# A change to a kernel

A Trainium2 kernel in raw Bass. Each change is traced through the code before it is run; then its result is given, and at the end why.

## The inputs

From the reference program:

~~~python
D_MODEL = 1024
BATCH = 1
SEQ = 512
DEPTH = 1
CHUNK = 64
HEAD_DIM = 64
D_MIX = D_MODEL
LRU_WIDTH = D_MIX // 2
LRU_BLOCKS = LRU_WIDTH // HEAD_DIM
LRU_BLOCK_DIM = LRU_WIDTH // LRU_BLOCKS
CONV_WIDTH = 4
LRU_C = 8.0
SWA_HEADS = D_MIX // 4 // HEAD_DIM
SWA_KV_HEADS = max(SWA_HEADS // 2, 1)
SWA_GROUP = SWA_HEADS // SWA_KV_HEADS
SWA_WIDTH = SWA_HEADS * HEAD_DIM
WINDOW = 128
SWA_NW = WINDOW // CHUNK
SB_HEADS = D_MIX // 4 // HEAD_DIM
SB_WIDTH = SB_HEADS * HEAD_DIM
SB_BLOCK = 128
SPLIT_SIZES = (LRU_WIDTH, LRU_WIDTH, SWA_WIDTH, SWA_KV_HEADS * HEAD_DIM, SWA_KV_HEADS * HEAD_DIM, SB_WIDTH, SB_WIDTH, SB_WIDTH)
PROJ_WIDTH = sum(SPLIT_SIZES)
NUM_BUCKETS = 32
MAX_DISTANCE = 128
N_EXPERTS = 32
TOP_K = 4
D_EXPERT = D_MODEL
SWIGLU_ALPHA = 1.702
SWIGLU_LIMIT = 7.0
MOE_BLOCK = 256
DN_ALPHA = (2 * DEPTH) ** 0.25
DN_BETA = (8 * DEPTH) ** -0.25
LN_EPS = 1e-5
RMS_EPS = 1e-6
kernel_name = 'hybrid_lru_swa_stickbreak_moe_deepnorm'
def setup_inputs(seed: int = 0) -> dict:
    key = jax.random.key(seed)
    k = jax.random.split(key, 32)
    L, D = DEPTH, D_MODEL
    def nrm(i, shape, scale):
        return scale * jax.random.normal(k[i], shape, jnp.float32)
    u = jax.random.uniform(k[31], (L, LRU_WIDTH), jnp.float32, 0.9, 0.999)
    a0 = u ** (1.0 / LRU_C)
    lru_lambda = jnp.log(a0) - jnp.log1p(-a0)
    return {
        'x': nrm(0, (BATCH, SEQ, D), 1.0),
        'ln_in_g': 1.0 + nrm(1, (D,), 0.02),
        'ln_in_b': nrm(2, (D,), 0.02),
        'rel_bias': nrm(3, (NUM_BUCKETS, SWA_HEADS), 0.5),
        'w_in': nrm(4, (L, D, PROJ_WIDTH), D ** -0.5),
        'b_in': nrm(5, (L, PROJ_WIDTH), 0.01),
        'conv_w': nrm(6, (L, CONV_WIDTH, LRU_WIDTH), CONV_WIDTH ** -0.5),
        'conv_b': nrm(7, (L, LRU_WIDTH), 0.01),
        'w_rg_a': nrm(8, (L, LRU_BLOCKS, LRU_BLOCK_DIM, LRU_BLOCK_DIM), LRU_BLOCK_DIM ** -0.5),
        'b_rg_a': nrm(9, (L, LRU_WIDTH), 0.01),
        'w_rg_x': nrm(10, (L, LRU_BLOCKS, LRU_BLOCK_DIM, LRU_BLOCK_DIM), LRU_BLOCK_DIM ** -0.5),
        'b_rg_x': nrm(11, (L, LRU_WIDTH), 0.01),
        'lru_lambda': lru_lambda,
        'sinks': nrm(12, (L, SWA_HEADS), 0.5),
        'grp_gain': 1.0 + nrm(13, (L, D_MIX), 0.02),
        'w_out': nrm(14, (L, D_MIX, D), DN_BETA * D_MIX ** -0.5),
        'b_out': nrm(15, (L, D), 0.01),
        'ln1_g': 1.0 + nrm(16, (L, D), 0.02),
        'ln1_b': nrm(17, (L, D), 0.02),
        'w_router': nrm(18, (L, D, N_EXPERTS), D ** -0.5),
        'b_router': nrm(19, (L, N_EXPERTS), 0.01),
        'w_exp_in': nrm(20, (L, N_EXPERTS, D, 2 * D_EXPERT), D ** -0.5),
        'b_exp_in': nrm(21, (L, N_EXPERTS, 2 * D_EXPERT), 0.01),
        'w_exp_out': nrm(22, (L, N_EXPERTS, D_EXPERT, D), DN_BETA * D_EXPERT ** -0.5),
        'b_exp_out': nrm(23, (L, N_EXPERTS, D), 0.01),
        'ln2_g': 1.0 + nrm(24, (L, D), 0.02),
        'ln2_b': nrm(25, (L, D), 0.02),
    }
def setup_inputs(seed=0):
    import zlib
    import numpy as np
    out = dict(_drawn_inputs(seed))
    spreads = {}
    factors = {'b_rg_a': 24.066,
     'b_rg_x': 8.0,
     'sinks': 7.746,
     'grp_gain': 3.163,
     'b_out': 3.976,
     'b_router': 3.049,
     'b_exp_in': 8.0,
     'b_exp_out': 8.0,
     'ln2_g': 8.094,
     'ln2_b': 7.99}
    for name, (base, spread) in spreads.items():
        noise = np.random.default_rng([zlib.crc32(name.encode()), seed]).standard_normal(out[name].shape)
        drawn = base * np.exp(spread * noise) if base else spread * noise
        out[name] = jnp.asarray(drawn.astype(out[name].dtype))
    for name, factor in factors.items():
        out[name] = (out[name] * factor).astype(out[name].dtype)
    return out
~~~

## The kernel

This version passes the check below. Parts that the changes do not touch are left out, as marked.

~~~python
import math
from contextlib import ExitStack
import concourse.bass as bass
import numpy as np
from concourse import mybir
F32 = mybir.dt.float32
F32R = mybir.dt.float32r
BF16 = mybir.dt.bfloat16
I32 = mybir.dt.int32
ALU = mybir.AluOpType
ACT = mybir.ActivationFunctionType
AX = mybir.AxisListType
P = 128
# ... lines 14 to 19 left out
NCH = SEQ // CHUNK
BKT = 32
NREL = 192
E = 32
TOPK = 4
F = 1024
# ... lines 26 to 55 left out
IN_JOBS = [("x0", "x1"), ("x2", "x3"), ("bq0", "bq1"), ("bk0", "bk1"), ("bv0", "bv1"), ("sq0", "sq1"),
           ("sk", "sv"), ("g0", "g1"), ("g2", "g3")]
# ... lines 58 to 93 left out
    large = np.minimum(large, nb - 1)
    return np.where(rel > 0, nb, 0) + np.where(n < exact, n, large)
def is_first(v):
    return isinstance(v, int) and v == 0
def constant_table():
    c = np.zeros((P, NCONST), np.float32)
    p, f = np.arange(P)[:, None], np.arange(P)[None, :]
    c[:, C_ID:C_ID + P] = p == f
    c[:, C_TRI:C_TRI + P] = p >= f
    c[:, C_STRICT:C_STRICT + P] = p < f
    c[:, C_ONES:C_ONES + P] = 1
    c[:, C_IOTA:C_IOTA + P] = f
    c[:BKT, C_REL:C_REL + NREL] = t5_buckets()[None, :] == np.arange(BKT)[:, None]
    c[:, C_EIOTA:C_EIOTA + E] = E - np.arange(E)[None, :]
    for i in range(NT):
        c[:, C_TOK + PICKED * i:C_TOK + PICKED * i + 4] = np.concatenate(
            [p, np.full((P, 1), P * i), np.zeros((P, 1)), np.ones((P, 1))], axis=1)
    c[:, C_DUMP] = SEQ + np.arange(P)
    c[:, C_NEG_DUMP] = -c[:, C_DUMP]
    c[:, C_EPS] = RMS_EPS
    return c
GROUPS = [(512, (0, 1, 2, 3)), (256, (4, 5)), (256, (6, 7))]
NORM_ORDER = [0, 1, 2]
IN_ORDER_K = [k for g in NORM_ORDER for k in GROUPS[g][1]]
def normed_by(g):
    return sum(len(GROUPS[n][1]) for n in NORM_ORDER[:NORM_ORDER.index(g) + 1])
def sum_bank(i):
    return 2 * ((i + FIRST_PAIR) % 2)
def jobs(*names):
    return [("job", name) for name in names]
def split(*names):
# ... lines 125 to 134 stand in the diff
         + jobs("q0", "v0", "v1", "v2", "v3") + [("norm", 0), ("squares", 1)] + jobs("q1") + [("a", 3), ("norm", 1)]
         + [("early", 0), ("squares", 2)] + jobs("q2") + [("norm", 2)])
SPLITS = [name for what, name in STEPS if what == "split"]
AFTER_USE = {"sq1": "bq1", "sk": "bk0", "sv": "bk1", "g0": "sq1", "g1": "bv0", "g2": "sq0", "g3": "sv"}
TURNED = {"u0": "bv0", "u1": "bv1", "u2": "sv"}
EARLY, EARLY_AFTER = 2, "v3"
JOBS = [name for what, name in STEPS if what == "job"]
JOB = {name: n for n, name in enumerate(JOBS)}
FIRST_PAIR = 0
assert JOB[f"q{NORM_ORDER[-1]}"] % 4 not in (sum_bank(0), sum_bank(0) + 1)
DONE_WITH = [max(JOB[name] for name in names) + 1 for names in IN_JOBS]
def hybrid_layer(nc, t, out):
    ctx = ExitStack()
    with ctx:
        def sem(name):
            return ctx.enter_context(nc.semaphore(name))
        def sb(name, shape, dt=F32, where=ctx):
            return where.enter_context(nc.sbuf_tensor(name, shape, dt))
        def dram(name, shape, dt=F32):
            return nc.dram_tensor(name, shape, dt, kind="Internal").ap()
        h1_dram = dram("h1_dram", [SEQ, D])
        res_dram = dram("res_dram", [SEQ, D])
        acc_dram = dram("acc_dram", [SEQ + P, D])
        rel_dram = dram("rel_dram", [4, CHUNK, NREL])
        bias_dram = dram("bias_dram", [E, 4, 3, 512], BF16)
        psum = ctx.enter_context(nc.psum_tensor("banks", [P, 8, 512], F32))
        cst = sb("cst", [P, NCONST])
        vec = sb("vec", [P, NVEC])
        def rounded(name, shape):
            with ExitStack() as under:
                return sb(name, shape, F32R, under)
        w_low = rounded("w_low", [P, MIX_RAW, CW])
# ... lines 167 to 173 left out
        reach = sb("reach", [P, E])
        ov_int = sb("ov_int", [P, OVER + 1], I32)
        limit = sb("limit", [P, 1])
        gated_limit = sb("gated_limit", [P, 1])
        dst_row = sb("dst_row", [P, BEHIND + 1], I32)
        slot = sb("slot", [P, BEHIND + 1, 2])
        ident = cst[:, C_ID:C_ID + P]
        tri = cst[:, C_TRI:C_TRI + P]
        strict = cst[:, C_STRICT:C_STRICT + P]
        ones = cst[:, C_ONES:C_ONES + P]
        first_parts = ExitStack()
        hi0 = sb("hi0", [P, CW], F32R, first_parts)
        lo0 = sb("lo0", [P, CW], F32R, first_parts)
        x0_hi = sb("x0_hi", [P, KD, SLOTS], F32R, first_parts)
        x0_lo = sb("x0_lo", [P, KD, SLOTS], F32R, first_parts)
        hi1 = sb("hi1", [P, CW], F32R, first_parts)
        first_parts.close()
        mix = ExitStack()
        def mb(name, shape, dt=F32):
            return sb(name, shape, dt, mix)
        y_halves = rounded("y_halves", [P, KD, SEQ])
        y = mb("y", [P, KD, SEQ])
        h_hi = rounded("h_hi", [P, KD, SEQ])
        hT = mb("hT", [P, KD, SEQ])
        affine_halves = rounded("affine_halves", [P, 2, KD, P])
        affine = mb("affine", [P, 2, D])
        gain_b, shift_b = affine[:, 0, :], affine[:, 1, :]
        h_lo = rounded("h_lo", [P, KD, SEQ])
        x = mb("x", [P, NT, D])
        sbq = mb("sbq", [P, 4, SEQ])
        vpad = mb("vpad", [P, NT, 4, P])
        qbd = mb("qbd", [P, 2, NCH, P])
# ... lines 206 to 212 stand in the diff
        tmp = mb("tmp", [P, SEQ])
        later = mb("later", [P, 3, P])
        stats = mb("stats", [P, NT, 2, 6])
        mv = mb("mv", [P, NT, 2])
        rstd = mb("rstd", [P, NT])
        off0 = mb("off0", [P, NT])
        q8 = mb("q8", [P, 4])
        half_b = mb("half_b", [P, 8])
        sp_a = mb("sp_a", [P, 4])
        sp_b = mb("sp_b", [P, 4])
        sp_c = mb("sp_c", [P, 4])
        sp_d = mb("sp_d", [P, 4])
        pos_hs = mb("pos_hs", [P, 4])
        neg_hs = mb("neg_hs", [P, 4])
        mx = mb("mx", [P, 16])
        nmx = mb("nmx", [P, 16])
        psums = mb("psums", [P, 16])
        esink = mb("esink", [P, 16])
        w_rt = mb("w_rt", [P, KD, E])
        b_rt = mb("b_rt", [1, E])
        left = mb("left", [P, NT, E])
        hot_b = mb("hot_b", [P, NT, E], BF16)
        strict_b = mb("strict_b", [P, P], BF16)
        ones_b = mb("ones_b", [P, P], BF16)
        cand = mb("cand", [P, NT, E])
        top = mb("top", [P, NT, 8])
        above = mb("above", [P, NT, E])
        level = mb("level", [P, NT, E])
        restart = mb("restart", [P, NT, E])
        sel_first = mb("sel_first", [P, FIRST, NT, SLOTS], BF16)
        tok_first = mb("tok_first", [P, FIRST, NT, PICKED], BF16)
        got_first = mb("got_first", [P, FIRST, 3])
# ... lines 245 to 253 left out
            n = int(np.prod(shape))
            part = spare[:, used:used + n]
            used += n
            assert used <= spare.shape[1]
            if len(shape) == 2:
                return part.rearrange("p (a b) -> p a b", a=shape[0])
            return part.rearrange("p (a b c) -> p a b c", a=shape[0], b=shape[1])
        conv_in = in_slots(LRU_TILES, SEQ + 3)
        xc = in_slots(LRU_TILES, SEQ)
        sbk = in_slots(2, SEQ)
        kdup = in_slots(2, CHUNK + SEQ)
        vdup = in_slots(NT, 2, P)
        vshift = in_slots(NT, 2, P)
        zl = in_slots(2, KALL)
        z, lg = zl[:, 0, :], zl[:, 1, :]
        wrg = in_slots(LRU_TILES, 2, P)
        sel0 = tmp[:, :].rearrange("p (i s) -> p i s", i=NT)
        t_a, t_x = (raw[:, s, :].rearrange("p (c s) -> p c s", c=LRU_TILES) for s in (MIX_RAW, MIX_RAW + 1))
        rms = [kdup[:, 0, 0:SEQ], kdup[:, 1, 0:SEQ], tmp[:, :]]
        squares = [conv_in[:, c, 0:SEQ] for c in range(4)]
        squares += [vshift[:, 2 * c:2 * c + 2, :, :].rearrange("p a b c -> p (a b c)") for c in range(2)]
        squares += [sbk[:, c, :] for c in range(2)]
        scaled = [sbq[:, 2 * i:2 * i + 2, :].rearrange("p a s -> p (a s)") for i in range(2)]
        scaled += [vpad[:, 2 * i:2 * i + 2, :, :].rearrange("p a b c -> p (a b c)") for i in range(2)]
        scaled_pad = qbd[:, 0, :, :].rearrange("p a b -> p (a b)")
        h1T = hT
        hF = y
        def tile_pair(k):
            return y_halves[:, k:k + 2, :].rearrange("p a (k n) -> p (a k) n", n=P)
        first_gain, first_shift = affine_halves[:, 0, :, :], affine_halves[:, 1, :, :]
        w_hi = {"bq1": first_gain, "bk0": first_shift, "bk1": tile_pair(4), "bv0": tile_pair(2), "bv1": tile_pair(6),
                "sq0": half_b4[:, :, :], "sq1": first_gain, "sk": first_shift, "sv": tile_pair(4), "g0": first_gain,
# ... lines 286 to 292 stand in the diff
        param_in = sem("param_in")
        rel_in, row_in, wide_in = sem("rel_in"), sem("row_in"), sem("wide_in")
        rel_ready, rel_copied, rel_out = sem("rel_ready"), sem("rel_copied"), sem("rel_out")
        band_in = sem("band_in")
        zeroed = sem("zeroed")
        var_ready, std_ready, off0_ready, xn_ready = sem("var_ready"), sem("std_ready"), sem("off0_ready"), sem("xn_ready")
        hT_ready, hT_even, hT_odd = sem("hT_ready"), sem("hT_even"), sem("hT_odd")
        res_ready, bout_in = sem("res_ready"), sem("bout_in")
        x_out, x_back = [sem(f"x_out{i}") for i in range(NT)], [sem(f"x_back{i}") for i in range(NT)]
        h_hi_done, h_lo_done = sem("h_hi_done"), sem("h_lo_done")
        w_hi_done, w_lo_done = sem("w_hi_done"), sem("w_lo_done")
        mix_in = [sem(f"mix_in{s}") for s in range(MIX_RAW)]
        raw_in = [sem(f"raw_in{s}") for s in range(RAW)]
        small_ready = sem("small_ready")
        sp_exp = sem("sp_exp")
        job_ready, job_copied = sem("job_ready"), sem("job_copied")
        z_ready, z_logs = sem("z_ready"), sem("z_logs")
        sp_ready, later_ready = sem("sp_ready"), sem("later_ready")
        sums_ready, sums_used = sem("sums_ready"), sem("sums_used")
        w_exp, w_ready = sem("w_exp"), sem("w_ready")
        av_ready, av_copied, even_done = sem("av_ready"), sem("av_copied"), sem("even_done")
        kdup_ready, vshift_ready = sem("kdup_ready"), sem("vshift_ready")
        conv_ready = sem("conv_ready")
        win_max, win_exp, win_prob = sem("win_max"), sem("win_exp"), sem("win_prob")
        lru_exp, lru_om, lru_sqrt, lru_out = sem("lru_exp"), sem("lru_om"), sem("lru_sqrt"), sem("lru_out")
        y_sq, yn_ready = sem("y_sq"), sem("yn_ready")
        out_ready, out_added = sem("out_ready"), sem("out_added")
        var1_ready, std1_ready, h1_ready = sem("var1_ready"), sem("std1_ready"), sem("h1_ready")
        ln1_in = sem("ln1_in")
        bsrc_in, bsrc_free, table_out = sem("bsrc_in"), sem("bsrc_free"), sem("table_out")
        h1_out = sem("h1_out")
        acc_scaled, acc_out = sem("acc_scaled"), sem("acc_out")
# ... lines 325 to 357 left out
        with mix, nc.Block() as block:
            @block.sync
            def _(sp):
                for i in range(NT):
                    sp.dma_start(x[:, i, :], t["x"][P * i:P * i + P, :]).then_inc(x_in[i], 16)
                for g in range(MIX_CHUNKS):
                    if g == 1:
                        sp.dma_start(relb[:, :], t["rel_bias"]).then_inc(rel_in, 16)
                        sp.dma_start(gain_b, wide(t["ln_in_g"])).then_inc(wide_in, 16)
                        sp.dma_start(shift_b, wide(t["ln_in_b"])).then_inc(wide_in, 16)
                        sp.dma_start(wrg[:, :, :, :], t["w_rg"]).then_inc(row_in, 16)
                    if g == MIX_RAW:
                        sp.dma_start(bout_b[:, :], wide(t["b_out"])).then_inc(bout_in, 16)
                        sp.dma_start(w_rt[:, :, :], t["w_router"].rearrange("(k p) e -> p k e", p=P)).then_inc(rt_in, 16)
                        sp.dma_start(b_rt[:, :], t["b_router"]).then_inc(rt_in, 16)
                    if g >= MIX_RAW:
                        sp.wait_ge(job_ready, DONE_WITH[g - MIX_RAW])
                    sp.dma_start(mixer_raw(g), mixer_chunk(g)).then_inc(mix_in[g % MIX_RAW], 16)
                    if g == MIX_RAW:
                        for i in range(NT):
                            sp.wait_ge(res_ready, i + 1)
                            sp.dma_start(res_dram[P * i:P * i + P, :], x[:, i, :]).then_inc(x_out[i], 16)
                sp.wait_ge(job_ready, JOB["g3"] + 1)
                for i in range(NT):
                    sp.dma_start(x[:, i, :], res_dram[P * i:P * i + P, :]).then_inc(x_back[i], 16)
                def ahead(s):
                    e, c = divmod((s - MIX_RAW) % RAW, IN_CHUNKS)
                    sp.dma_start(raw[:, s, :], t["w_exp_in"][e, P * c:P * c + P, :]).then_inc(raw_in[s], 16)
                sp.wait_ge(lru_out, LRU_TILES)
                for s in range(MIX_RAW, MIX_RAW + 2):
                    ahead(s)
                sp.wait_ge(yn_ready, KD)
                for s in range(MIX_RAW + 2, RAW):
# ... lines 391 to 397 stand in the diff
                        sp.wait_ge(out_ready, 2 * NT)
                        for s in range(MIX_RAW):
                            ahead(s)
                    sp.wait_ge(h1_ready, i + 1)
                    sp.dma_start(h1_dram[P * i:P * i + P, :], x[:, i, :]).then_inc(h1_out, 16)
                    sp.wait_ge(acc_scaled, i + 1)
                    sp.dma_start(acc_dram[P * i:P * i + P, :], scaled[i]).then_inc(acc_out, 16)
                sp.dma_start(acc_dram[SEQ:SEQ + P, :], scaled_pad).then_inc(acc_out, 16)
                sp.wait_ge(h1_out, 16 * NT)
                sp.wait_ge(acc_out, 16 * (NT + 1))
                sp.wait_ge(table_out, 16 * 3)
            @block.scalar
            def _(act):
                act.dma_start(vec[:, :], t["channel_params"]).then_inc(param_in, 16)
                act.dma_start(cst[:, :], t["constants"]).then_inc(cst_in, 16)
                act.wait_ge(first_set, 1)
                act.activation(first[:, :], first[:, :], ACT.Sqrt)
                def normalise(i):
                    act.wait_ge(off0_ready, i + 1)
                    act.activation(x[:, i, :], x[:, i, :], ACT.Identity, scale=rstd[:, i:i + 1],
                                   bias=off0[:, i:i + 1]).then_inc(xn_ready, 1)
                for i in range(NT):
                    act.wait_ge(var_ready, i + 1)
                    act.activation(rstd[:, i:i + 1], rstd[:, i:i + 1], ACT.Sqrt).then_inc(std_ready, 1)
                    if i:
                        normalise(i - 1)
                normalise(NT - 1)
                act.wait_ge(param_in, 16)
                for k in range(0, KD, 2):
                    act.wait_ge(hT_ready, k + 1)
                    act.activation(hF[:, k, :], psum[:, k, :], ACT.Identity, scale=vec[:, V_LNG + k:V_LNG + k + 1],
                                   bias=vec[:, V_LNB + k:V_LNB + k + 1]).then_inc(hT_even, 1)
# ... lines 430 to 432 left out
                def job(name):
# ... lines 434 to 437 left out
                    if kind == "bq":
                        for b in range(2):
                            r = slice(64 * b, 64 * b + 64)
                            last = act.activation(sbq[r, 2 * c + b, :], bank[r, :], ACT.Identity, scale=0.125,
                                                  bias=q8[r, 2 + c:3 + c])
                    elif kind == "bk":
                        last = act.activation(sbk[:, c, :], bank, ACT.Identity,
                                              bias=vec[:, V_BIN + 14 + c:V_BIN + 15 + c])
                    elif kind == "bv":
                        last = act.activation(v_turned[name], bank, ACT.Identity,
                                              bias=vec[:, V_BIN + 16 + c:V_BIN + 17 + c])
                    elif kind == "u" and c < 2:
# ... lines 450 to 452 left out
                    elif kind == "sq":
                        for b in range(2):
                            r = slice(64 * b, 64 * b + 64)
                            last = act.activation(qbd[r, c, :, 64 * b:64 * b + 64],
                                                  bank[r, :].rearrange("p (c q) -> p c q", c=NCH), ACT.Identity,
                                                  scale=0.125, bias=q8[r, c:c + 1])
                    elif name == "sk":
                        for j in range(2):
                            r = slice(64 * j, 64 * j + 64)
                            last = act.activation(kdup[r, j, CHUNK:CHUNK + SEQ], bank[r, :], ACT.Identity,
                                                  bias=vec[r, V_BIN + 10:V_BIN + 11])
                    elif name == "sv":
                        last = act.activation(v_turned[name], bank, ACT.Identity, bias=vec[:, V_BIN + 11:V_BIN + 12])
                    elif name == "u2":
                        src = bank.rearrange("p (i j d) -> p i j d", i=NT, j=2)
                        for b in range(2):
                            last = act.activation(vdup[:, :, :, 64 * b:64 * b + 64], src, ACT.Copy)
                    elif kind == "x":
                        last = act.activation(conv_in[:, c, 3:3 + SEQ], bank, ACT.Identity,
                                              bias=vec[:, V_BIN + c:V_BIN + c + 1])
                    elif kind == "g":
                        last = act.activation(y[:, c, :], bank, ACT.Gelu_apprx_tanh,
                                              bias=vec[:, V_BIN + 4 + c:V_BIN + 5 + c])
                    elif kind in ("w", "t"):
                        last = act.activation(prob[:, 4 * c:4 * c + 4, :], bank.rearrange("p (m k) -> p m k", m=4),
                                              ACT.Copy)
                    elif kind == "q":
                        last = act.activation(rms[c], bank, ACT.Sqrt, scale=1.0 / GROUPS[c][0],
                                              bias=cst[:, C_EPS:C_EPS + 1])
                    elif kind == "v":
                        j = c // 2
                        for b in range(2):
                            r = slice(64 * b, 64 * b + 64)
                            src = bank[r, :].rearrange("p (c b q) -> p c b q", b=2, q=CHUNK)
                            at = 4 * CHUNK * (c % 2)
                            last = act.activation(y[r, 4 + j, at:at + 4 * CHUNK].rearrange("p (c q) -> p c q", c=4),
                                                  src[:, :, b, :], ACT.Copy)
                    else:
                        dst = (t_a if c % 2 == 0 else t_x)[:, c // 2, :]
                        last = act.activation(dst, bank, ACT.Tanh, scale=0.5, bias=half_b[:, c:c + 1])
# ... lines 493 to 499 stand in the diff
                            act.wait_ge(small_ready, 2)
                        job(n)
                    elif what == "halves":
                        for a in range(2):
                            act.activation(h_hi[:, 4 * a:4 * a + 4, :], hF[:, 4 * a:4 * a + 4, :], ACT.Copy).then_inc(h_hi_done, 1)
                    elif what == "split":
                        if n == SPLITS[0]:
                            act.wait_ge(res_ready, NT)
                        if n == "bk1":
                            act.wait_ge(h_lo_done, NT)
                        if n in AFTER_USE:
                            act.wait_ge(job_ready, JOB[AFTER_USE[n]] + 1)
                        g = chunk_of[n][0]
                        act.wait_ge(mix_in[g % MIX_RAW], 16 * (g // MIX_RAW + 1))
                        act.activation(w_hi[n], raw_half(n), ACT.Copy).then_inc(w_hi_done, 1)
                    elif what == "rel":
                        act.wait_ge(hT_odd, KD // 2)
                        act.wait_ge(rel_ready, 1)
                        act.activation(rel_sb[:, :], psum[0:4, 4, 0:NREL], ACT.Copy).then_inc(rel_copied, 1)
                        act.wait_ge(rel_copied, 1)
                        act.dma_start(rel_dram, rel_sb[:, None, :].broadcast_to([4, CHUNK, NREL])).then_inc(rel_out, 16)
                    elif what == "z":
                        act.wait_ge(z_ready, n + 1)
                        if n:
                            act.wait_ge(sums_used, n)
                        def from_psum(dst, fn):
                            act.activation(dst[:, 0:512], psum[:, 4, :], fn)
                            act.activation(dst[:, 512:KALL].rearrange("p (b s) -> p b s", b=2),
                                           psum[:, 5:7, 0:384], fn)
                        from_psum(lg, ACT.Abs)
                        act.drain()
                        act.activation(lg, lg, ACT.Exp, scale=-1.0)
                        if n % 2:
                            act.wait_ge(even_done, n // 2 + 1)
                        elif n:
# ... lines 535 to 538 left out
                    elif what == "s":
                        act.wait_ge(sums_used, n + 1)
                        act.activation(z, z, ACT.Exp).then_inc(w_exp, 1)
                    elif what == "a" and n % 2:
                        act.wait_ge(av_ready, n // 2 + 1)
                        act.activation(y[:, 6 + n // 2, :], psum[:, 7, :], ACT.Copy).then_inc(av_copied, 1)
                    elif what == "lru" and n == 0:
# ... lines 546 to 560 left out
                    elif what == "lru" and n == 1:
# ... lines 562 to 565 left out
                    elif what == "window":
# ... lines 567 to 575 left out
                    elif what == "squares":
# ... lines 577 to 595 left out
                        act.activation(h1T[:, :, P * (i - 1):P * i],
                                       psum[:, 4:6, :].rearrange("p a (k s) -> p (a k) s", k=4),
                                       ACT.Copy).then_inc(h1T_copied, 1)
                act.wait_ge(top_ready, 1)
                act.activation(left[:, :, :], left[:, :, :], ACT.Exp).then_inc(top_exp, 1)
                act.wait_ge(limit_set, 1)
                act.activation(gated_limit[:, :], limit[:, :], ACT.Gelu_apprx_sigmoid)
                act.wait_ge(rt_ready, 1)
                act.wait_ge(raw_in[ring_slot(1)], 16)
                act.activation(hi1[:, :], raw[:, ring_slot(1), :], ACT.Copy).then_inc(hi_done, 1)
                act.wait_ge(x0_half_ready, 1)
                act.activation(x0_hi[:, 0:4, :], psum[:, 6, :].rearrange("p (b s) -> p b s", s=SLOTS),
                               ACT.Copy).then_inc(x0_half_hi, 1)
            @block.gpsimd
            def _(pool):
                pool.memset(first[:, :], 1.0).then_inc(first_set, 1)
                pool.memset(sbq[:, :, :], 0.0)
                pool.memset(qbd[:, :, :, :], 0.0)
                pool.memset(vpad[:, :, :, :], 0.0)
                pool.memset(conv_in[:, :, 0:3], 0.0)
                pool.memset(kdup[:, :, 0:CHUNK], 0.0)
                pool.drain()
                pool.memset(vshift[0:64, 0, :, :], 0.0).then_inc(zeroed, 1)
                pool.wait_ge(wide_in, 16 * 2)
                pool.wait_ge(hT_ready, KD)
                pool.wait_ge(xn_ready, NT)
                for i in range(NT):
                    pool.tensor_tensor(x[:, i, :], x[:, i, :], gain_b, ALU.mult)
                    pool.drain()
                    pool.tensor_tensor(x[:, i, :], x[:, i, :], shift_b, ALU.add).then_inc(res_ready, 1)
                def split_biases(h):
# ... lines 627 to 640 stand in the diff
                    pool.wait_ge(w_exp, h + 1)
                    for b in range(NT):
                        blk = z[:, KOFF[b]:KOFF[b] + P]
                        last = pool.affine_select(out=blk, in_=blk, compare_op=ALU.is_gt, fill=0.0, base=0,
                                                  pattern=[[1, P]], channel_multiplier=-1)
                    last.then_inc(w_ready, 1)
                    if h >= 2:
                        split_biases(h - 2)
                pool.drain()
                pool.memset(rank[:, :, E:E + 1], -1.0)
                pool.memset(gate_parts[:, :, :, E:E + 1], 0.0)
                pool.memset(scaled_pad, 0.0)
                for i in range(NT):
                    pool.wait_ge(h1_ready, i + 1)
                    pool.tensor_scalar(scaled[i], x[:, i, :], ALPHA_DN, None, ALU.mult).then_inc(acc_scaled, 1)
            @block.vector
            def _(dve):
                def offset(i):
                    dve.wait_ge(std_ready, i + 1)
                    dve.reciprocal(rstd[:, i:i + 1], rstd[:, i:i + 1])
                    dve.drain()
                    dve.tensor_scalar(off0[:, i:i + 1], mv[:, i, 0:1], rstd[:, i:i + 1], -1.0, ALU.mult,
                                      ALU.mult).then_inc(off0_ready, 1)
                for i in range(NT):
                    dve.wait_ge(x_in[i], 16)
                    for n in range(2):
                        dve.bn_stats(stats[:, i, n, :], x[:, i, 512 * n:512 * n + 512])
                    dve.drain()
                    dve.bn_aggr(mv[:, i, :], stats[:, i, :, :])
                    dve.drain()
                    dve.tensor_scalar(rstd[:, i:i + 1], mv[:, i, 1:2], LN_EPS, None, ALU.add).then_inc(var_ready, 1)
                    if i:
# ... lines 673 to 703 left out
                    dve.drain()
                dve.tensor_tensor(sp_c[:, :], sp_c[:, :], sp_a[:, :], ALU.mult)
                dve.drain()
                dve.scalar_tensor_tensor(sp_d[:, :], sp_c[:, :], 2.0, sp_d[:, :], ALU.mult, ALU.add)
                dve.drain()
                dve.tensor_scalar(pos_hs[:, :], sp_d[:, :], 4.0, None, ALU.mult)
                dve.tensor_scalar(neg_hs[:, :], sp_d[:, :], -4.0, None, ALU.mult).then_inc(small_ready, 1)
                def group_norm(g):
                    dve.wait_ge(job_copied, JOB[f"q{g}"] + 1)
                    dve.reciprocal(rms[g], rms[g])
                    dve.drain()
                    for c in GROUPS[g][1]:
                        dve.scalar_tensor_tensor(y[:, c, :], y[:, c, :], vec[:, V_GAIN + c:V_GAIN + c + 1],
                                                 rms[g], ALU.mult, ALU.mult).then_inc(yn_ready, 1)
                for what, n in STEPS:
                    if what == "z":
                        dve.wait_ge(z_logs, n + 1)
                        dve.scalar_tensor_tensor(lg, z, 0.0, lg, ALU.max, ALU.add)
                        dve.drain()
                        for b in range(NT):
                            blk = lg[:, KOFF[b]:KOFF[b] + P]
                            last = dve.tensor_tensor(blk, blk, strict, ALU.mult)
                        last.then_inc(sp_ready, 1)
                        dve.drain()
                        dve.tensor_tensor(later[:, 0:2, :].rearrange("p a s -> p (a s)"), lg[:, KOFF[1] + P:KOFF[2]],
                                          lg[:, KOFF[2]:KOFF[3]], ALU.add)
                        dve.tensor_tensor(later[:, 2, :], lg[:, KOFF[2] + P:KOFF[3]], lg[:, KOFF[3]:KALL], ALU.add)
                        dve.drain()
                        dve.tensor_tensor(later[:, 1, :], later[:, 1, :], lg[:, KOFF[3]:KALL],
                                          ALU.add).then_inc(later_ready, 1)
                    elif what == "s":
                        dve.wait_ge(sums_ready, n + 1)
# ... lines 736 to 742 stand in the diff
                    elif (what, n) == ("job", "sk"):
                        dve.wait_ge(job_copied, JOB["sk"] + 1)
                        dve.tensor_copy(kdup[64:128, 0, :], kdup[0:64, 0, :])
                        dve.tensor_copy(kdup[0:64, 1, :], kdup[64:128, 1, :]).then_inc(kdup_ready, 1)
                    elif what == "halves":
                        dve.wait_ge(h_hi_done, 2)
                        for i in range(NT):
                            dve.wait_ge(x_out[i], 16)
                            dve.tensor_tensor(h_lo[:, 2 * i:2 * i + 2, :], hF[:, 2 * i:2 * i + 2, :],
                                              h_hi[:, 2 * i:2 * i + 2, :].bitcast(F32), ALU.subtract).then_inc(h_lo_done, 1)
                    elif what == "split":
                        dve.wait_ge(w_hi_done, SPLITS.index(n) + 1)
                        dve.tensor_tensor(low_half(n), raw_half(n), w_hi[n].bitcast(F32),
                                          ALU.subtract).then_inc(w_lo_done, 1)
                    elif (what, n) == ("job", "u2"):
                        dve.wait_ge(job_copied, JOB["u2"] + 1)
                        dve.tensor_copy(vshift[64:128, :, :, :], vdup[0:64, :, :, :])
                        dve.tensor_copy(vshift[0:64, 1:NT, :, :], vdup[64:128, 0:NT - 1, :, :]).then_inc(vshift_ready, 1)
                    elif what == "job" and n[0] == "x":
                        c = int(n[1])
                        dve.wait_ge(job_copied, JOB[n] + 1)
                        dve.tensor_scalar(xc[:, c, :], conv_in[:, c, 0:SEQ], vec[:, V_CONVW + c:V_CONVW + c + 1],
                                          vec[:, V_CONVB + c:V_CONVB + c + 1], ALU.mult, ALU.add)
                        for w in range(1, 4):
                            dve.drain()
                            v = V_CONVW + 4 * w + c
                            last = dve.scalar_tensor_tensor(xc[:, c, :], conv_in[:, c, w:w + SEQ], vec[:, v:v + 1],
                                                            xc[:, c, :], ALU.mult, ALU.add)
                        last.then_inc(conv_ready, 1)
                    elif what == "window":
                        dve.wait_ge(band_in, 16 * 4)
                        dve.tensor_copy(band0[:, :, CHUNK:P], band[:, :, CHUNK:P])
                        dve.memset(band0[:, :, 0:CHUNK], NEG)
                        dve.drain()
                        dve.wait_ge(job_copied, JOB["w3"] + 1)
# ... lines 778 to 789 left out
                    elif what == "weights":
# ... lines 791 to 797 left out
                    elif what == "decay":
# ... lines 799 to 806 left out
                    elif what == "lru" and n == 1:
# ... lines 808 to 810 left out
                    elif what == "lru" and n == 2:
                        dve.wait_ge(job_copied, JOB["g3"] + 1)
                        for c in range(LRU_TILES):
                            dve.tensor_tensor(y[:, c, :], y[:, c, :], xc[:, c, :], ALU.mult).then_inc(lru_out, 1)
                    elif what == "norm":
# ... lines 816 to 822 left out
                for i in range(NT):
# ... lines 824 to 836 left out
                    dve.tensor_scalar(x[:, i, :], x[:, i, :], mv[:, i, 0:1], rstd[:, i:i + 1], ALU.subtract, ALU.mult)
# ... lines 838 to 852 left out
                dve.tensor_tensor(lo0[:, :], raw[:, ring_slot(0), :], hi0[:, :].bitcast(F32),
                                  ALU.subtract).then_inc(lo_done, 1)
# ... lines 855 to 862 left out
                dve.tensor_tensor(left[:, :, :], logit, top[:, :, 0:1].broadcast_to([P, NT, E]),
                                  ALU.subtract).then_inc(top_ready, 1)
# ... lines 865 to 893 left out
                for m in range(3):
# ... lines 895 to 897 left out
                    if m < 2:
                        dve.tensor_tensor(left[:, :, :], gate[:, :, :] if m == 0 else left[:, :, :], part, ALU.subtract)
# ... lines 900 to 904 left out
                dve.tensor_scalar(rank[:, :, 0:E], cand[:, :, :], 1.0, None, ALU.subtract)
# ... lines 906 to 919 left out
                dve.tensor_tensor(x0_lo[:, 0:4, :], psum[:, 6, :].rearrange("p (b s) -> p b s", s=SLOTS),
                                  x0_hi[:, 0:4, :].bitcast(F32), ALU.subtract).then_inc(x0_half_lo, 1)
            @block.tensor
            def _(pe):
# ... lines 924 to 930 left out
                def job(name):
# ... lines 932 to 942 left out
                    if name[0] == "w":
                        pe.wait_ge(kdup_ready, 1)
                        for i in range(4):
                            j, c = divmod(4 * int(name[1]) + i, NCH)
                            last = pe.matmul(bank[:, P * i:P * i + P], qbd[:, j, c, :],
# ... lines 948 to 998 left out
                def logits(h):
                    pe.wait_ge(job_copied, JOB["bk1"] + 1)
# ... lines 1001 to 1043 left out
                for what, n in STEPS:
                    if what == "job":
                        job(n)
                    elif what == "early":
                        pe.wait_ge(job_copied, JOB[EARLY_AFTER] + 1)
                        project(0, 0, IN_ORDER_K[:EARLY])
                    elif what == "rel":
# ... lines 1051 to 1055 left out
                    elif what == "z":
                        logits(n)
                    elif what == "s":
                        suffix_sums(n)
                    elif what == "a":
# ... lines 1061 to 1135 left out
        glu_lin = eb("glu_lin", [P, 2 * F])
        glu, lin = glu_lin[:, 0:F], glu_lin[:, F:2 * F]
# ... lines 1138 to 1192 left out
        with ex, nc.Block() as block:
            @block.sync
            def _(sp):
# ... lines 1196 to 1209 left out
                def rows(w, e, r0, n):
                    return w[bass.ds(e, 1), r0:r0 + n, :].rearrange("a r n -> (a r) n")
                def bias(v, e):
                    if not is_first(v):
                        sp.wait_ge(hidden_ready, v)
                    for n in range(4):
                        src = bias_dram[bass.ds(e, 1), n, :, :].rearrange("a m c -> (a m) c")
# ... lines 1217 to 1220 left out
                with sp.Fori(1, E - 1) as i:
                    for c in range(half, IN_CHUNKS):
                        load(rows(t["w_exp_in"], i, P * c, P), i - 1, begins(1) + c)
                    for c in range(OUT_CHUNKS):
                        load(pairs(i - 1, c), i - 1, begins(1) + IN_CHUNKS + c)
                    for c in range(half):
                        load(rows(t["w_exp_in"], i + 1, P * c, P), i - 1, begins(2) + c)
# ... lines 1228 to 1249 left out
                with sp.If(more > 0):
# ... lines 1251 to 1254 left out
                    with sp.Fori(0, OVER) as n:
                        e = sp.value_load(ov_int[0:1, bass.ds(n, 1)], min_val=0, max_val=E - 1)
                        bias(E + n, e)
                        for c in range(EXP_CHUNKS):
                            if c < IN_CHUNKS:
                                load(rows(t["w_exp_in"], e, P * c, P), n, MAIN + c)
# ... lines 1261 to 1359 left out
            def _(pool):
                def held():
                    pool.sem_inc(pool_steps, 1)
                def pick(v, e, base=None):
# ... lines 1364 to 1368 left out
                    if base is not None:
                        pool.tensor_tensor(rank_e[:, :], rank_e[:, :], base, ALU.subtract)
# ... lines 1371 to 1442 left out
            def _(dve):
                def part(turn, c0):
# ... lines 1445 to 1448 left out
                    dve.tensor_tensor(lo[:, c0 % PARTS, :], raw[:, ring_slot(c0), :], w_hi.bitcast(F32),
                                      ALU.subtract).then_inc(lo_done, 1)
# ... lines 1451 to 1466 left out
                def x_part(v):
                    dve.wait_ge(x_hi_done, v + 1)
                    dve.tensor_tensor(x_lo[:, :, :], psum[:, 6:8, :].rearrange("p a (b s) -> p (a b) s", s=SLOTS),
                                      x_hi[:, :, :].bitcast(F32), ALU.subtract).then_inc(x_lo_done, 1)
                def a_part(v):
                    dve.wait_ge(a_hi_done, v + 1)
                    dve.tensor_tensor(a_lo[:, :, :], psum[:, 6:8, :].rearrange("p a (b s) -> p (a b) s", s=SLOTS),
                                      a_hi[:, :, :].bitcast(F32), ALU.subtract).then_inc(a_lo_done, 1)
# ... lines 1475 to 1482 left out
                def over_count():
# ... lines 1484 to 1490 left out
                    dve.tensor_tensor(extra[:, :], reach[:, :], extra[:, :], ALU.subtract)
# ... lines 1492 to 1494 left out
                dve.tensor_tensor(x0_lo[:, 4:KD, :], psum[:, 7, :].rearrange("p (b s) -> p b s", s=SLOTS),
                                  x0_hi[:, 4:KD, :].bitcast(F32), ALU.subtract).then_inc(x_lo_done, 1)
# ... lines 1497 to 1532 left out
                dve.scalar_tensor_tensor(y_lo, psum[:, 4:6, :].rearrange("p a n -> p (a n)"), slot[:, 1, 1:2],
                                         y_hi.bitcast(F32), ALU.mult, ALU.subtract).then_inc(y_lo_done, 1)
                def over_list():
# ... lines 1536 to 1549 left out
                    dve.scalar_tensor_tensor(ov_int[:, 0:OVER], ov_base[:, 0:OVER], float(E), ov_e[:, :], ALU.mult,
                                             ALU.subtract)
                    dve.tensor_tensor(ov_tmp[:, :, :], n_at, begin, ALU.subtract)
# ... lines 1553 to 1584 left out
                def scale_and_shift(i):
                    b = SUM_BANK[i]
                    dve.scalar_tensor_tensor(s[:, i, :].rearrange("p (a n) -> p a n", a=2), psum[:, b:b + 2, :],
                                             mv2[:, i, 0:1], gain2.rearrange("p (a n) -> p a n", a=2), ALU.subtract, ALU.mult)
# ... lines 1589 to 1617 left out
            def _(pe):
# ... lines 1619 to 1635 left out
                def offer(i):
                    r = slice(E * i, E * i + E)
# ... lines 1638 to 1657 left out
                def first_product(v, turn, c0, pick_next=None, dummy=0):
# ... lines 1659 to 1684 left out
                    for n in range(4):
                        r = slice(32 * n, 32 * n + 4)
# ... lines 1687 to 1778 left out
def laid_out(inputs):
# ... lines 1780 to 1787 left out
    for g, name in enumerate(("w_rg_a", "w_rg_x")):
        for n in range(8):
            r = slice(64 * (n % 2), 64 * (n % 2) + 64)
            w_rg[r, n // 2, g, r] = a[name][0, n]
    return {
# ... lines 1793 to 1801 left out
        "w_exp_in": a["w_exp_in"][0], "b_exp_in": a["b_exp_in"][0],
# ... lines 1803 to 1805 left out
~~~

## The check

Each version is built for the chip and then run in the instruction-level simulator with its race detector on. The run must end, and the outputs must be finite and agree with the reference within bounds. A version can fail by a data race, a semaphore race, a deadlock, NaN or inf, wrong values, a read of memory that it has not written, or a refusal by the build. The simulator fills memory that was never written with NaN and refuses most reads of bytes that still belong to an earlier tile.

## Change 1, to the kernel above

~~~diff
--- before.py
+++ after.py
@@ -125,10 +125,10 @@
     return [("split", name) for name in names]
 STEPS = (jobs("x0") + [("rel", 0)] + jobs("x1") + [("halves", 0)] + jobs("x2") + split("bq1") + jobs("x3") + split("bk0")
          + jobs("bq0") + split("bk1") + jobs("r0", "r1", "r2", "r3", "bq1") + split("bv0") + jobs("r4", "r5", "r6", "r7")
-         + split("bv1", "sq0") + [("lru", 0), ("decay", 0)] + jobs("bk0") + split("sq1") + jobs("bk1")
+         + split("bv1", "sq0") + [("lru", 0), ("decay", 0)] + jobs("bk0", "bk1") + split("sq1")
          + [("z", 0)] + jobs("bv0") + split("sk", "sv") + jobs("bv1", "u0") + [("s", 0)] + jobs("sq0", "u1") + [("z", 1)]
          + [("a", 0)] + jobs("sq1") + split("g0", "g1", "g2") + jobs("sk") + [("lru", 1), ("s", 1)] + jobs("sv")
-         + split("g3") + [("z", 2)] + [("a", 1)] + jobs("u2", "g0", "w0", "w1", "w2", "w3")
+         + split("g3") + [("scan", 0), ("z", 2)] + [("a", 1)] + jobs("u2", "g0", "w0", "w1", "w2", "w3")
          + [("window", 0), ("s", 2), ("weights", 0)] + jobs("g1")
          + [("z", 3)] + jobs("g2") + [("a", 2)] + jobs("g3", "t0", "t1", "t2", "t3")
          + [("lru", 2), ("squares", 0), ("s", 3)]
@@ -206,7 +206,7 @@
         bout_b = mb("bout_b", [P, D])
         relb = mb("relb", [BKT, 4])
         half_b4 = rounded("half_b4", [P, KD, P])
-        bias_parts = mb("bias_parts", [3 * E, 2 * F], BF16)
+        bias_parts = mb("bias_parts", [P, 2 * F], BF16)
         rel_sb = mb("rel_sb", [4, NREL])
         band = mb("band", [P, 2, P])
         band0 = mb("band0", [P, 2, P])
@@ -286,7 +286,8 @@
                 "g1": tile_pair(2), "g2": half_b4[:, :, :], "g3": tile_pair(4)}
         v_turned = {"bv0": y[:, 0, :], "bv1": y[:, 1, :], "sv": y[:, 0, :]}
         chunk_of = {name: (g, half) for g, names in enumerate(IN_JOBS) for half, name in enumerate(names)}
-        bsrc = qbd[0:3 * E, :, :, :].rearrange("p a b c -> p (a b c)")[:, 0:F]
+        PART_ROWS = [0, 2 * E, 3 * E]
+        bsrc = qbd[:, :, :, :].rearrange("p a b c -> p (a b c)")[:, 0:F]
         x_in = [sem(f"x_in{i}") for i in range(NT)]
         cst_in = sem("cst_in")
         first_set = sem("first_set")
@@ -391,7 +392,7 @@
                     ahead(s)
                 sp.wait_ge(bsrc_free, 2)
                 for m in range(3):
-                    sp.dma_start(bias_dram[:, :, m, :], bias_parts[E * m:E * m + E, :].rearrange("e (n c) -> e n c", n=4))\
+                    sp.dma_start(bias_dram[:, :, m, :], bias_parts[PART_ROWS[m]:PART_ROWS[m] + E, :].rearrange("e (n c) -> e n c", n=4))\
                       .then_inc(table_out, 16)
                 for i in range(NT):
                     if i == NT - 1:
@@ -493,7 +494,7 @@
                     last.then_inc(job_copied, 1)
                 def load_biases(h):
                     for m in range(3):
-                        act.dma_start(bsrc[E * m:E * m + E, :], t["b_exp_in"][:, F * h:F * h + F]).then_inc(bsrc_in, 16)
+                        act.dma_start(bsrc[PART_ROWS[m]:PART_ROWS[m] + E, :], t["b_exp_in"][:, F * h:F * h + F]).then_inc(bsrc_in, 16)
                 for what, n in STEPS:
                     if what == "job":
                         if n == "bq0":
@@ -627,14 +628,16 @@
                     pool.wait_ge(bsrc_in, 16 * 3 * (h + 1))
                     pool.wait_ge(job_ready, JOB["g2"] + 1)
                     parts = bias_parts[:, F * h:F * h + F]
-                    pool.tensor_copy(parts, bsrc)
+                    pool.drain()
+                    pool.tensor_copy(parts[0:E, :], bsrc[0:E, :])
+                    pool.drain()
+                    last = pool.tensor_copy(parts[PART_ROWS[1]:P, :], bsrc[PART_ROWS[1]:P, :])
                     for m in range(1, 3):
-                        for k in range(m, 3):
-                            rows = slice(E * k, E * k + E)
-                            pool.drain()
-                            pool.tensor_tensor(bsrc[rows, :], bsrc[rows, :], parts[rows, :], ALU.subtract)
-                            pool.drain()
-                            last = pool.tensor_copy(parts[rows, :], bsrc[rows, :])
+                        rows = slice(PART_ROWS[m], P)
+                        pool.drain()
+                        pool.tensor_tensor(bsrc[rows, :], bsrc[rows, :], parts[rows, :], ALU.subtract)
+                        pool.drain()
+                        last = pool.tensor_copy(parts[rows, :], bsrc[rows, :])
                     last.then_inc(bsrc_free, 1)
                     pool.drain()
                 for h in range(4):
@@ -736,7 +739,7 @@
                         dve.tensor_tensor(z[:, 0:512], z[:, 0:512], psum[:, 4, :], ALU.subtract)
                         z2 = z[:, 512:KALL].rearrange("p (b s) -> p b s", b=2)
                         dve.tensor_tensor(z2, z2, psum[:, 5:7, 0:384], ALU.subtract).then_inc(sums_used, 1)
-                        if n == 1:
+                    elif what == "scan":
                             dve.drain()
                             for c in range(LRU_TILES):
                                 dve.tensor_tensor_scan(xc[:, c, :], t_a[:, c, :], t_x[:, c, :], 0.0, ALU.mult, ALU.add)
~~~

### Trace

1. The hunks in order.
 - STEPS: `bk1` moves ahead of `split("sq1")`, and a new `("scan", 0)` lands between `split("g3")` and `("z", 2)`.
 - `bias_parts` grows from 96 to 128 partitions, still 2048 bf16 wide.
 - `PART_ROWS = [0, 64, 96]` is new, and `bsrc` covers all 128 partitions of `qbd`.
 - The three sync DMAs into `bias_dram` read rows 0:32, 64:96, 96:128.
 - The ACT `load_biases` DMAs write the same three row ranges of `bsrc`.
 - `split_biases` on Pool becomes one copy of 0:32, one of 64:128, then subtract and copy over `slice(PART_ROWS[m], P)`.
 - The DVE scan moves from `s` with n == 1 to its own branch.

2. Do job and split indices shift? `JOBS` filters only "job" entries: before, `bk0`, `bk1`; after, `bk0`, `bk1`. `SPLITS` still has `sq0`, then `sq1`, then `sk`. So `JOB[...]`, `DONE_WITH`, the `sum_bank` assertion and `SPLITS.index(n) + 1` keep every value. Only the interleaving on ACT changes: the copy out for `bk1` precedes the `sq1` conversion.

3. Can that interleaving deadlock? ACT now reaches `job("bk1")` before `act.activation(w_hi["sq1"], ...)`. The `bk1` product needs the `bk1` halves, split before `r0`, and nothing of `sq1`. On DVE `("job", "bk1")` matches no action branch, so DVE goes on to `split sq1` and waits for `w_hi_done`, which ACT raises after its `bk1` copy. The sq1 split waits for `job_ready >= JOB["bq1"] + 1`, already earlier on PE, and for the mix chunk holding `sq0` and `sq1`, already awaited by `split sq0`. The exact waits in the PE `job` are left out, but the `w_lo_done` needed for `bk1` has a smaller index than that of `sq1`. No cycle appears.

4. Is `w_hi["sq1"]` overwritten too early? It is `first_gain`, last used by `bq1`, and `AFTER_USE` keeps `"sq1": "bq1"`. Delaying the write only adds distance. The K operand `sbk` is gated on PE by `pe.wait_ge(job_copied, JOB["bk1"] + 1)`, whose count is unchanged.

5. Does the scan branch run exactly once, after its inputs? Old place: DVE `("lru", 1)`, then `s` 1, then drain and four scans. New place: `("lru", 1)`, `("s", 1)`, job `sv`, `split g3`, `scan`. The same engine writes in `lru` 1 (lines left out) and then `dve.drain()` still opens the scan body, so same-engine results have landed; the drain matters, since the Trainium skill's VectorE page says program order alone does not make a same-engine read safe. The deeper indentation after `elif what == "scan":` is uniform, so Python accepts it. The old `if n == 1:` goes away and takes no wait with it, because `sums_ready` remains in the `s` branch.

6. Who reads `xc`, and who reuses `t_a`, `t_x`? The only printed reader after the scan is `lru` 2: `dve.tensor_tensor(y[:, c, :], y[:, c, :], xc[:, c, :], ALU.mult)`. Between them lie `z` 2 and `z` 3, each with several `dve.drain()`. The scans carried no `then_inc`, so no semaphore count moves with them. `t_a`, `t_x` sit in raw slots MIX_RAW and MIX_RAW + 1, reloaded only after `sp.wait_ge(lru_out, LRU_TILES)`, which follows the multiply on DVE. That closes the reload hazard.

7. Does moving `w_lo_done` for `g3` and `sums_used` relative to the scan matter? `sums_used` was already raised before the scan. `w_lo_done` for `g3` now fires earlier relative to the scan, but it releases only PE work on `g3` weights, whose high half is `tile_pair(4)` in `y_halves`, not `xc` or the raw slots of the scan. An unhandled "scan" on ACT and PE: ACT's printed chain already skips steps such as "decay" and "norm", and PE's printed part skips "split"; the tails of those chains are left out. `z` 2 has no input from the scan.

8. Split arithmetic for half h = 0, columns 0:1024. All three loaded groups hold b.
 - Copy rows 0:32: parts = bf16(b).
 - Copy rows 64:128: parts = bf16(b) for both other groups.
 - m = 1, rows 64:128: bsrc = b − hi, parts = mid.
 - m = 2, rows 96:128: bsrc = b − hi − mid, parts = low.
 So 0:32 holds hi, 64:96 mid, 96:128 low. The table DMAs with m = 0, 1, 2 pick rows 0, 64, 96: the same values as before. For h = 1, columns 1024:2048 repeat this.

9. Are rows ever read unwritten? Rows 32:64 of `bias_parts` are never written, and no printed access reads them: the slices are 0:32 and 64:128. Of `bsrc`, rows 64:96 and 96:128 are filled by m = 1 and m = 2 of `load_biases`, waited for with `16 * 3 * (h + 1)` = 48, then 96. Only three DMAs per half run, and the second half's are meant to follow `bsrc_free` (call sites left out), so 48 means all three landed.

10. Are the Pool instructions ordered? The 0:32 copy, drain, 64:128 copy, drain, subtract 64:128, drain, copy, drain, subtract 96:128, drain, copy with `bsrc_free`. Each overlapping pair has a drain between, so the final increment follows every earlier read of `bsrc`, including the 0:32 copy. `last` ends as the m = 2 copy. The DMAs for h = 1 and the table DMAs waiting on `bsrc_free >= 2` are therefore covered.

11. Are partitions legal, and does the wider range hit another owner? Starts are 0, 64 and 96 with 32, 64 and 32 partitions; none crosses past 128, and operands in each instruction start alike. `half_b4` is allocated and released at once just before `bias_parts`, both 4096 bytes per partition, so they overlay. Rows 96:128 newly overlap `w_hi["g2"]` there. The line `pool.wait_ge(job_ready, JOB["g2"] + 1)` stays ahead of the first write, and g2 is its last printed user, whose product follows the DVE subtraction.

12. `qbd` rows 96:128 are newly overwritten by the load DMA. The earlier reader is `pe.matmul(... qbd[:, j, c, :] ...)` in the `w` jobs, reading every partition, so whatever wait guards rows 0:96 (call site left out) guards these rows too. `scaled_pad`, also `qbd[:, 0]`, is zeroed by Pool after the last split and a drain, and after `bsrc_in` reached 96. Space: the allocator reserves bytes on all 128 partitions, so the size per partition is unchanged.

13. Weighing: no count, index or value moved wrongly. The riskiest new access is the Pool write of `bias_parts` rows 96:128 over the g2 weights, closed by the `job_ready` wait on g2. The moved scan is closed by its own drain and by the drains before `lru` 2. The forecast is a pass, with residual doubt only in the left-out call sites.

Verdict before the run: it passes the check (chance of passing: 90 in 100).

### Result

The version passed the check. It also gave the right result on a Trainium2 chip.

## Why change 1 passed

A near version failed with a data race:

~~~text
RaceCondition: Serialization hazard (Pool instruction with Q7 core 4 reading SBUF partitions 64-79 then Pool instruction with Q7 core 0 reading SBUF partitions 64-79): the earlier instruction is Pool instruction #32 and engine Pool is only synchronized with Pool instructions through #28 when the current instruction issues; two Q7 cores both reading, or both writing, the same 16 SBUF partitions at the same time can corrupt data and hang the Pool engine (seen on trn2 hardware). Make the Pool engine wait for the earlier instruction's completion before it issues the current one.
Earlier instruction:
[cut]
~~~

From that version to this one:

~~~diff
--- before.py
+++ after.py
@@ -629,5 +629,7 @@
                     pool.wait_ge(job_ready, JOB["g2"] + 1)
                     parts = bias_parts[:, F * h:F * h + F]
+                    pool.drain()
                     pool.tensor_copy(parts[0:E, :], bsrc[0:E, :])
+                    pool.drain()
                     last = pool.tensor_copy(parts[PART_ROWS[1]:P, :], bsrc[PART_ROWS[1]:P, :])
                     for m in range(1, 3):
~~~

The risky place is the new start partition in `split_biases`. In a Pool compute instruction the Q7 cores count from the operand's start partition: an instruction starting at 0 gives partitions 64-79 to core 4, while `bsrc[PART_ROWS[1]:P, :]`, starting at 64, gives them to core 0. Just before the split, `affine_select` works on `z`, all 128 partitions from 0. It touches other bytes than `bsrc`, but the rule goes by the 16 partitions a core reads, not by bytes. The waits on `bsrc_in` and `job_ready` do not wait for Pool itself.

The near version lacked `pool.drain()` before and after the 0:32 copy. Its message names core 4, then core 0, reading 64-79, with Pool synchronized only through #28 when the earlier instruction is #32. That pair is likely the last `affine_select` and the 64:128 copy. The 0:32 copy between them reaches only cores 0 and 1 on 0-31. Either of the two added drains stands between that pair; dropping just one is not run.

The later change of start from 64 to 96 has a drain on each side, and the `pool.drain()` closing `split_biases` precedes the next head's `affine_select`. The rule comes from the message; the skill's GPSIMD page supplies that consecutive Pool instructions are no barrier between cores.

The trace in hindsight. The forecast was right. The nearest to decisive is step 10, which lists the drains, but it judges "each overlapping pair" by bytes, begins at the 0:32 copy, and so skips the first new drain and the `affine_select` before it. Step 11 checks the starts 0, 64 and 96 for legality only and never maps Q7 cores. The real risk was therefore not tested, though a drain it listed does close it. Step 13 ranks the overlay on the g2 weights as riskiest. Steps 3, 5, 7, 9 and 12 rested partly on left-out lines; the pass settles those doubts for the simulator run, and the chip run gave the right result.

To carry over. When a change moves the start partition of a Pool instruction, map its Q7 cores from that start and compare them, by 16-partition group and whatever the bytes, with every Pool instruction since the last drain of Pool or wait for Pool's own completion, including the ones before the edited block.
